# A change to a kernel

A Trainium2 kernel in raw Bass. Each change is traced through the code before it is run; then its result is given, and at the end why.

## The inputs

From the reference program:

~~~python
D_MODEL = 2048
BATCH = 1
SEQ = 256
DEPTH = 1
GLA_W = 3 * D_MODEL // 8
MLSTM_W = 3 * D_MODEL // 8
SGU_W = D_MODEL - GLA_W - MLSTM_W
GLA_HEADS = 4
GLA_DV = GLA_W // GLA_HEADS
GLA_DK = GLA_DV // 2
GLA_GATE_RANK = 16
GLA_GATE_TAU = 16.0
MLSTM_HEADS = 4
MLSTM_DV = MLSTM_W // MLSTM_HEADS
MLSTM_DK = MLSTM_DV // 2
CONV_WIDTH = 4
SGU_GROUPS = 4
SGU_CH = SGU_W // SGU_GROUPS
SGU_BLOCK = 128
REC_CHUNK = 64
D_FF = -(-8 * D_MODEL // 768) * 256
EPS = 1e-6
kernel_name = "hymba_style_gla_mlstm_gmlp_hybrid"
_drawn_inputs = setup_inputs
def setup_inputs(seed: int = 0) -> dict:
    key = jax.random.key(seed)
    ks = jax.random.split(key, 20)
    L, D = DEPTH, D_MODEL
    nrm = lambda k, shape, scale: jax.random.normal(k, shape, jnp.float32) * scale
    p = sum(_proj_sizes())
    gk = GLA_HEADS * GLA_DK
    mk = MLSTM_HEADS * MLSTM_DK
    return {
        "x": nrm(ks[0], (BATCH, SEQ, D), 1.0),
        "norm_mix": 1.0 + nrm(ks[1], (L, D), 0.1),
        "w_in": nrm(ks[2], (L, D, p), D ** -0.5),
        "gla_a2": nrm(ks[3], (L, GLA_GATE_RANK, gk), GLA_GATE_RANK ** -0.5),
        "gla_ab": nrm(ks[4], (L, gk), 0.1),
        "gla_norm": 1.0 + nrm(ks[5], (L, GLA_W), 0.1),
        "ml_conv": nrm(ks[6], (L, CONV_WIDTH, 2 * mk), CONV_WIDTH ** -0.5),
        "ml_ib": nrm(ks[7], (L, MLSTM_HEADS), 0.1),
        "ml_fb": 3.0 + 3.0 * jax.random.uniform(ks[8], (L, MLSTM_HEADS), jnp.float32),
        "ml_norm": 1.0 + nrm(ks[9], (L, MLSTM_W), 0.1),
        "sgu_ln_g": 1.0 + nrm(ks[10], (L, SGU_W), 0.1),
        "sgu_ln_b": nrm(ks[11], (L, SGU_W), 0.1),
        "sgu_w": nrm(ks[12], (L, SGU_GROUPS, SGU_BLOCK, SGU_BLOCK), SGU_BLOCK ** -0.5),
        "sgu_b": 1.0 + nrm(ks[13], (L, SGU_GROUPS, SGU_BLOCK), 0.1),
        "w_out": nrm(ks[14], (L, D, D), D ** -0.5),
        "norm_ffn": 1.0 + nrm(ks[15], (L, D), 0.1),
        "w_gu": nrm(ks[16], (L, D, 2 * D_FF), D ** -0.5),
        "w_down": nrm(ks[17], (L, D_FF, D), D_FF ** -0.5),
        "norm_final": 1.0 + nrm(ks[18], (D,), 0.1),
    }
def setup_inputs(seed=0):
    import zlib
    import numpy as np
    out = dict(_drawn_inputs(seed))
    spreads = {}
    factors = {'gla_ab': 3.929, 'ml_ib': 64.0, 'sgu_ln_b': 2.737}
    for name, (base, spread) in spreads.items():
        noise = np.random.default_rng([zlib.crc32(name.encode()), seed]).standard_normal(out[name].shape)
        drawn = base * np.exp(spread * noise) if base else spread * noise
        out[name] = __import__('jax').numpy.asarray(drawn.astype(out[name].dtype))
    for name, factor in factors.items():
        out[name] = (out[name] * factor).astype(out[name].dtype)
    return out
~~~

## The kernel

This version passes the check below. Parts that the changes do not touch are left out, as marked.

~~~python
from contextlib import ExitStack
import concourse.bass as bass
from concourse import mybir
F32 = mybir.dt.float32
F32R = mybir.dt.float32r
I8 = mybir.dt.int8
ALU = mybir.AluOpType
ACT = mybir.ActivationFunctionType
AX_X = mybir.AxisListType.X
P = 128
D = 2048
T = 256
NB = T // P
H = 4
DV = 192
DK = 96
AW = H * DV
CW = D - 2 * AW
RANK = 16
TAU = 16.0
FF = 5632
EPS = 1e-6
KC = D // P
FC = FF // P
GW = 512
UC = 2
R = 4
# ... lines 28 to 30 left out
MQ, MK, MV, MO, MI, MF = 2320, 2704, 3088, 3856, 4624, 4628
SU, SV = 4632, 5144
IN_GROUPS = [(GQ, GW, 0), (GW, GW, GW), (2048, 272, 2048), (1024, GW, 1024), (1536, GW, 1536),
             (MQ, GW, MQ), (MQ + GW, GW, MQ + GW), (MO + GW, 264, MO + GW),
             (SV, GW, 0), (SU, GW, MQ), (MQ + 1024, GW, MQ + 1024), (MO, GW, MO)]
TOKW = 4632
UPG = KC // UC
UPD = FC // UC
NG_IN, NG_OUT, NG_FF, NG_DN = len(IN_GROUPS), D // GW, FF // GW, D // GW
U_OUT = NG_IN * UPG
U_FF = U_OUT + NG_OUT * UPG
U_DN = U_FF + NG_FF * 2 * UPG
FF_SUMMED = 3
FF_ORDER = [("gate", 3, 0, 0), ("gate", 4, 1, 1), ("gate", 5, 2, 2), ("seven", 0, 3, 3), ("gate", 6, 5, 7), ("gate", 7, 6, 8),
            ("seven", 1, 7, 9), ("up", 3, 9, 13), ("seven", 2, 10, 14)] + [("up", k, 8 + k, 14 + k) for k in range(4, UPG)]
FF_SLOTS = 22
FF_BASE = U_FF + 2 * UPG - FF_SLOTS
SEVEN_END = {k: v + 4 for kind, k, _i, v in FF_ORDER if kind == "seven"}
FF_SLOT_OF = {i - R: i - R for i in range(R)}
# ... lines 50 to 53 left out
def lin(j, m, c=0):
    p, o = j
    return o * m + c if p is None else p * (2 * m) + (o * m + c)
def ring(j, v):
    return (v + 2 * ((j[1] - 1) % 2)) % R
V_DN = FF_BASE + FF_SLOTS * NG_FF
MIX_A, MIX_C, MIX_B = [0, 1, 2], [6, 7], [3, 4, 5]
LEVEL_AT, AT_O_A, AT_OT_A = 38, 70, 82
AT_IF, AT_RAW, AT_AM, AT_MB = 66, 74, 78, 87
CONV_AT = [79, 84, 88, 93]
AT_V, AT_U, AT_LN, AT_MIXED, AT_OT_C = 76, 87, (83, 85), 88, 93
AT_TANH, AT_SC, AT_O_B, AT_OT_B, AT_MO = 95, 96, 99, 103, 100
MIXED_A, MIXED_C, MIXED_B = 6, 10, 16
WARM, WARM_X, WARM_W = 5, 1, 4
X_PARTS = [(0, 256), (256, 256), (512, 512), (1024, 512), (1536, 512)]
X_AHEAD = {1: (1,), 2: (2,), 4: (3, 4)}
X_AT = {0: 0, 1: 1, 2: 2, 4: 3, 6: 4}
LAST = 3
OUT_ORDER = [(n, k) for n in (0, 1) for k in MIX_A + MIX_C] + [(n, k) for n in (0, 1) for k in MIX_B] \
    + [(n, k) for n in (2, 3) for k in range(UPG)]
OUT_DONE = [U_OUT + max(i for i, (m, _k) in enumerate(OUT_ORDER) if m == n) + 1 for n in range(NG_OUT)]
SUMMED = 9
def down_order():
    out, q, v = [], U_DN, V_DN
    odd = [1, 3, 5, 7, 9, 11, 13, 15, 17, 19]
    for half in range(2):
        lead = odd[:2] if half == 0 else []
        between = odd[len(lead):len(lead) + SUMMED - 1]
        rest = sorted(set(range(UPD)) - set(range(0, 2 * SUMMED, 2)) - set(lead) - set(between))
        groups = [("pair", k) for k in lead]
        for i in range(SUMMED):
            groups.append(("seven", 2 * i))
            if i < SUMMED - 1:
                groups.append(("pair", between[i]))
        alone = (2, LAST)[half]
        groups += [("pair", k) for k in rest[:-alone]]
        groups += [("left", k) for k in rest[-alone:]] + [("right", k) for k in rest[-alone:]]
        for kind, k in groups:
            out.append((kind, half, k, q, v))
            q += 2 if kind in ("pair", "seven") else 1
            v += {"pair": 2, "seven": 4}.get(kind, 1)
    return out, v
DOWN, V_END = down_order()
SLOT_OF = {}
for _kind, _half, _k, _q, _v in DOWN:
    SLOT_OF[_q] = _v
    if _kind in ("pair", "seven"):
        SLOT_OF[_q + 1] = _v + 1
LAST_SEVEN = [max(i for i, d in enumerate(DOWN) if d[0] == "seven" and d[1] == h) for h in range(2)]
FIRST_RIGHT = [i for i, d in enumerate(DOWN) if d[1] == 1][0]
SPLIT = [(0, 5), (5, 7), (7, SUMMED)]
SPLIT_AT = [1, 5, 9]
OUT_AT = [112, 116, 123]
OUT_T_AT = [111, 115, 122]
def hybrid_layer(nc, x, norm_mix, w_in, gla_a2, gla_ab, gla_norm, ml_conv, ml_ib, ml_fb, ml_norm,
                 sgu_ln_g, sgu_ln_b, sgu_w, sgu_b, w_out, norm_ffn, w_gu, w_down, norm_final, out):
    ctx = ExitStack()
    with ctx:
        def sb(name, shape, dt=F32, where=None, align=32):
            return (where or ctx).enter_context(nc.sbuf_tensor(name, shape, dt, align_bytes=align))
        sems = {}
        def sem(name):
            if name not in sems:
                sems[name] = ctx.enter_context(nc.semaphore(name))
            return sems[name]
        ident = sb("ident", [P, P])
        cols = sb("cols", [P, 36])
        stat = sb("stat", [P, 96])
        ss_x, ms_x, rs_x = stat[:, 0:2], stat[:, 2:4], stat[:, 4:6]
        ss_h, ms_h, rs_h = stat[:, 6:14], stat[:, 14:16], stat[:, 16:18]
        ss_f, ms_f, rs_f = stat[:, 22:30], stat[:, 30:32], stat[:, 32:34]
        ss_a, ms_a, rs_a = stat[:, 34:42], stat[:, 42:50], stat[:, 50:58]
        minus_half = stat[:, 58:66]
        bn_c = stat[:, 66:78]
        mv_c = stat[:, 78:82]
        rs_c = stat[:, 82:84]
        tot_h, tot_f = stat[:, 84:86], stat[:, 86:88]
        stat_b = sb("stat_b", [P, 80])
        aT = stat_b[:, 0:8]
        mT = stat_b[:, 8:16]
        maxT = stat_b[:, 16:24]
# ... lines 135 to 145 left out
        s_hi = sb("s_hi", [P, 10, 4, P], F32R)
        nf_row = sb("nf_row", [P, D])
        junk_f = sb("junk_f", [P, 2 * GW])
        resid = ExitStack()
        x1 = sb("x1", [P, NB, D], where=resid)
        resid.close()
        ff_sum = sb("ff_sum", [P, 2, UC, GW])
        ff_hi = sb("ff_hi", [P, UC, 4, P], F32R)
        ff_lo = sb("ff_lo", [P, UC, 4, P], F32R)
        x1_kept = nc.dram_tensor("x1_kept", (T, D), F32, kind="Internal").ap()
# ... lines 156 to 192 left out
        rowsB = mixT_rows[0:H + 32, P:P + DK]
        x1f = x1[:, :, :].rearrange("p b n -> p (b n)")
        gn_row, mn_row = x1f[:, 0:AW], x1f[:, AW:2 * AW]
        lng_row, lnb_row = x1f[:, 1536:2048], x1f[:, 2048:2560]
# ... lines 197 to 202 left out
        PAD = T + 4
        def a21(t, g0, g1):
            return t[:, 0:4 * SUMMED, :].rearrange("p (g c) t -> p g c t", c=4)[:, g0:g1, 0, P:2 * P]
        def summands(g0, g1):
            return ((s_hi[:, g0:g1, 0:2, :], s_lo[:, g0:g1, :, :], s_32[:, g0:g1, :, :]),
                    (s_hi[:, g0:g1, 2, :], a21(actT_hi, g0, g1), a21(actT_hi32, g0, g1)),
                    (s_hi[:, g0:g1, 3, :], a21(actT_lo, g0, g1), a21(actT_lo32, g0, g1)))
        third_hi, third_lo, third_32 = (t[:, FC - 4:FC - 2, :] for t in (actT_hi, actT_lo, actT_lo32))
        def gl_u(b):
            return tok[:, b, GG:GG + GW]
        def gl_v(b):
            return tok[:, b, GV:GV + GW]
# ... lines 215 to 218 left out
        acc = ctx.enter_context(nc.psum_tensor("acc", [P, 4, GW], F32))
        mx = ctx.enter_context(nc.psum_tensor("mx", [P, 4, GW], F32))
        loaded = [sem(f"w_loaded{s}") for s in range(R)]
        hi_ready, lo_ready, unit_used = sem("w_hi_ready"), sem("w_lo_ready"), sem("unit_used")
        def weights(w, row0, c0, width):
            return w[row0:row0 + UC * P, bass.ds(c0, width)].rearrange("(k p) n -> p k n", p=P)
        block = ctx.enter_context(nc.Block())
        @block.sync
        def _(sp):
            def load(w, u, slot, row0, c0, width, first=False):
                if not first:
                    sp.wait_ge(lo_ready, u - R + 1)
                sp.dma_start(raw[:, slot, 0:UC * width].rearrange("p (k n) -> p k n", k=UC),
                             weights(w, row0, c0, width)).then_inc(loaded[slot], 16)
            def load_x(b, part):
                c0, width = X_PARTS[part]
                sp.dma_start(xin[:, b, c0:c0 + width],
                             x[b * P:(b + 1) * P, c0:c0 + width]).then_inc(sem(f"x_loaded{b}{part}"), 16)
# ... lines 237 to 254 left out
            def load_ff(j, k, i, up):
                sp.wait_ge(lo_ready, j * FF_SLOTS + (FF_BASE + FF_SLOT_OF[i - R] + 1))
                sp.dma_start(raw[:, i % R, :].rearrange("p (k n) -> p k n", k=UC),
                             weights(w_gu, k * UC * P, j * GW + (FF if up else 0), GW)).then_inc(loaded[i % R], 16)
# ... lines 259 to 265 left out
            def load_down(n, k, q):
                sp.wait_ge(lo_ready, SLOT_OF.get(q - R, V_DN + q - R - U_DN) + 1)
                sp.dma_start(raw[:, q % R, :].rearrange("p (k n) -> p k n", k=UC),
                             weights(w_down, k * UC * P, n * GW, GW)).then_inc(loaded[q % R], 16)
# ... lines 270 to 275 left out
            def store(b, q):
                sp.dma_start(out[b * P:(b + 1) * P, q * GW:(q + 1) * GW],
                             x1[:, b, q * GW:(q + 1) * GW]).then_inc(sem("y_stored"), 16)
            for q in range(2):
                sp.wait_ge(sem("y0_by_dve"), q + 1)
# ... lines 281 to 292 left out
        def _(pool):
            chain = [0]
            def link(ins):
                chain[0] += 1
                ins.then_inc(sem("pool_chain"), 1)
                pool.wait_ge(sem("pool_chain"), chain[0])
            def rsqrt_mean(dst, tmp, total, n, eps, done):
                link(pool.tensor_scalar(tmp, total, 1.0 / n, eps, ALU.mult, ALU.add))
                pool.tensor_tensor(dst, tmp, minus_half[:, 0:dst.shape[1]], ALU.pow).then_inc(done, 1)
# ... lines 302 to 311 left out
            for dst, src in ((a2[:, :], gla_a2), (ib_fb[:, 0:1], ml_ib.rearrange("(h a) -> h a", a=1)),
                             (ib_fb[:, 1:2], ml_fb.rearrange("(h a) -> h a", a=1)),
                             (gn_row, gla_norm.partition_broadcast(P)), (mn_row, ml_norm.partition_broadcast(P)),
                             (lng_row, sgu_ln_g.partition_broadcast(P)), (lnb_row, sgu_ln_b.partition_broadcast(P))):
                pool.dma_start(dst, src).then_inc(sem("small_loaded"), 16)
            pool.memset(ones[:, :], 1.0).then_inc(sem("consts"), 1)
# ... lines 318 to 333 left out
            pool.memset(scA[:, :, :], 0.0).then_inc(sem("consts"), 1)
            pool.memset(scB[:, :, :], 0.0).then_inc(sem("consts"), 1)
            pool.memset(g_k, 0.0).then_inc(sem("consts"), 1)
            pool.wait_ge(sem("sguw_loaded"), 16)
            pool.affine_select(out=sguw, in_=sguw, compare_op=ALU.is_ge, fill=0.0, base=0,
                               pattern=[[0, H], [-1, P]], channel_multiplier=1).then_inc(sem("sguw_tril"), 1)
            pool.wait_ge(sem("gla_squared"), NB * H)
            rsqrt_mean(rs_a, ms_a, ss_a, DV, EPS, sem("rs_a_ready"))
            pool.wait_ge(sem("bn_ready"), NB)
            rsqrt_mean(rs_c, mv_c.rearrange("p (b k) -> p b k", b=NB)[:, :, 1],
                       mv_c.rearrange("p (b k) -> p b k", b=NB)[:, :, 1], 1, 4 * EPS, sem("rs_c_ready"))
            pool.wait_ge(sem("ml_exp"), 2)
            pool.affine_select(out=scA[:, :, 0:P], in_=scA[:, :, 0:P], compare_op=ALU.is_ge, fill=0.0, base=0,
                               pattern=[[0, H], [1, P]], channel_multiplier=-1).then_inc(sem("ml_causal"), 1)
            pool.affine_select(out=scB[:, :, :], in_=scB[:, :, :], compare_op=ALU.is_ge, fill=0.0, base=0,
                               pattern=[[0, H], [1, P]], channel_multiplier=-1).then_inc(sem("ml_causal"), 1)
            pool.wait_ge(sem("ms_b_ready"), 1)
            rsqrt_mean(rs_b, ms_b, ms_b, 1, EPS, sem("rs_b_ready"))
            pool.wait_ge(sem("mix_lo"), MIXED_B)
            for b in range(NB):
                pool.dma_start(x1[:, b, :], x[b * P:(b + 1) * P, :]).then_inc(sem("x_again"), 16)
            pool.wait_ge(sem("tot_h_ready"), 1)
            rsqrt_mean(rs_h, ms_h, tot_h, D, EPS, sem("rs_h_ready"))
            pool.wait_ge(sem("residual_added"), 2 * NG_OUT)
            for b in range(NB):
                pool.dma_start(x1_kept[b * P:(b + 1) * P, :], x1[:, b, :]).then_inc(sem("x1_stored"), 16)
            pool.wait_ge(unit_used, V_DN)
            pool.wait_ge(sem("gate_used"), 2 * NG_FF)
            pool.wait_ge(sem("up_folded"), 2 * (NG_FF - 1))
            pool.wait_ge(sem("x1_stored"), 16 * NB)
            for b in range(NB):
                pool.dma_start(x1[:, b, :], x1_kept[b * P:(b + 1) * P, :]).then_inc(sem("x1_back"), 16)
            pool.dma_start(nf_row[:, :], norm_final.partition_broadcast(P)).then_inc(sem("nf_loaded"), 16)
            for b in range(NB):
                pool.wait_ge(sem("ms_f_ready"), b + 1)
                pool.tensor_tensor(rs_f[:, b:b + 1], ms_f[:, b:b + 1], minus_half[:, 0:1], ALU.pow)\
                    .then_inc(sem("rs_f_ready"), 1)
        @block.scalar
        def _(act):
            act.dma_start(xin[:, 1, 0:X_PARTS[0][1]], x[P:2 * P, 0:X_PARTS[0][1]]).then_inc(sem("x_loaded10"), 16)
            act.wait_ge(sem("ident_ready"), 1)
            act.activation(stat[:, 88:89], ident[:, 0:1], ACT.Copy).then_inc(sem("table_warm"), 1)
            def high(u, slot, width, uses, fresh=False):
                act.wait_ge(loaded[slot], uses)
                if not fresh:
                    act.wait_ge(unit_used, u - R + 1)
                act.activation(w_hi[:, slot, 0:UC * width], raw[:, slot, 0:UC * width], ACT.Copy)\
                   .then_inc(hi_ready, 1)
            def transposed_high(bank, c, dst, scale, done):
                for i in range(2):
                    act.activation(dst[:, c + i, :], mx[:, bank, i * T:(i + 1) * T], ACT.Copy, scale=scale(c + i))\
                       .then_inc(done, 1)
            def mix_high(batch, bank, c):
                act.wait_ge(sem("mixT_psum"), batch + 1)
                transposed_high(bank, c, mixT_hi, lambda _c: 0.5, sem("mix_hi"))
            def evacuate(g):
                _c0, width, at = IN_GROUPS[g]
                act.wait_ge(unit_used, (g + 1) * UPG)
                if g == 0:
                    act.wait_ge(sem("rs_x_ready"), 1)
                    act.wait_ge(sem("hT_lo_ready"), KC)
                if g == 8:
                    act.wait_ge(sem("gla_gate"), NB)
                if g == 9:
                    act.wait_ge(sem("ml_raw_psum"), 1)
                for b in range(NB):
                    act.activation(tok[:, b, at:at + width], acc[:, (g % 2) * 2 + b, 0:width], ACT.Copy,
                                   scale=rs_x[:, b:b + 1]).then_inc(sem("in_out"), 1)
            def softplus(buf, done):
                act.activation(buf, buf, ACT.Exp, scale=-1.0).then_inc(done, 1)
                act.wait_ge(done, 1)
                act.activation(buf, buf, ACT.Ln, bias=1.0).then_inc(done, 1)
            def squares(start, v0, ss, done):
                act.wait_ge(start, 1)
                for b in range(NB):
                    for h in range(H):
                        act.activation(tok[:, b, v0 + h * DV:v0 + (h + 1) * DV],
                                       mx[:, 2 * b + h // 2, (h % 2) * DV:(h % 2 + 1) * DV], ACT.Square,
                                       accum_out=ss[:, b * H + h:b * H + h + 1]).then_inc(done, 1)
            def out_squares(n):
                for b in range(NB):
                    act.wait_ge(sem("residual_added"), 2 * n + b + 1)
                    act.activation(scA[:, 0:2, :].rearrange("p h t -> p (h t)"), x1[:, b, n * GW:(n + 1) * GW],
                                   ACT.Square, accum_out=ss_h[:, b * NG_OUT + n:b * NG_OUT + n + 1])\
                       .then_inc(sem("h_squared"), 1)
                    act.wait_ge(sem("h_squared"), 2 * n + b + 1)
            def out_high(n):
                act.wait_ge(sem("x1T_psum"), n + 1)
                for i in range(2):
                    transposed_high((n % 2) * 2 + i, 4 * n + 2 * i, hT_hi, lambda c: cols[:, KC + c:KC + c + 1],
                                    sem("h2T_hi_ready"))
# ... lines 425 to 435 left out
            for u in range(UPG, U_FF):
# ... lines 437 to 485 left out
                if u == AT_TANH:
                    act.wait_ge(sem("ml_conv_done"), 8)
                    act.activation(gwork[:, 0:H * T], qTf, ACT.Tanh, scale=0.5).then_inc(sem("ml_tanh"), 1)
                    act.activation(gwork[:, H * T:2 * H * T], kTf, ACT.Tanh, scale=0.5).then_inc(sem("ml_tanh"), 1)
                for at, n_in, buf, col, name in ((AT_V, 18, gl_v, 0, "v"), (AT_U, 20, gl_u, MQ, "u")):
                    if u == at:
                        act.wait_ge(sem("in_out"), n_in)
                        act.wait_ge(sem("gla_squared"), NB * H)
# ... lines 494 to 498 left out
                    for b in range(NB):
                        if u == at + 3 + b:
                            act.wait_ge(sem(f"gelu_arg_{name}"), b + 1)
                            act.activation(buf(b), buf(b), ACT.Tanh, scale=GELU_C0).then_inc(sem(f"gelu_tanh_{name}"), 1)
# ... lines 503 to 524 left out
            def gate_silu(used, gates_read=None):
                act.wait_ge(unit_used, used)
                if gates_read is not None:
                    act.wait_ge(sem("act_ready"), gates_read)
                for b in range(NB):
                    act.activation(gate_s[:, b, :], acc[:, b, :], ACT.Silu, scale=rs_h[:, b:b + 1])\
                       .then_inc(sem("gate_used"), 1)
            def act_high(groups, c, kept=None):
                act.wait_ge(sem("actT_psum"), groups)
                act.activation(actT_hi[:, bass.ds(c, 4), :].rearrange("p c t -> p (c t)"),
                               mx[:, 0:2, :].rearrange("p k n -> p (k n)"), ACT.Copy).then_inc(sem("act_hi"), 1)
                if kept is not None:
                    act.activation(actT_lo32[:, bass.ds(kept, 1), P:2 * P].rearrange("p c t -> p (c t)"), mx[:, 0, P:2 * P],
                                   ACT.Copy).then_inc(sem("a21_kept"), 1)
# ... lines 539 to 554 left out
            def ff_high(j, i, v, c0=0):
                act.wait_ge(loaded[i % R], lin(j, 16 * 2 * UPG // R, 16 * ((U_FF + i) // R + 1)))
                act.wait_ge(unit_used, lin(j, FF_SLOTS, FF_BASE + v - R + 1))
                act.activation(w_hi[:, ring(j, v), c0:UC * GW], raw[:, i % R, c0:UC * GW], ACT.Copy).then_inc(hi_ready, 1)
            def ff_sum_high(j, d, v, made):
                act.wait_ge(sem("ff_w_sums"), lin(j, 2 * FF_SUMMED, made - 2 * FF_SUMMED))
                act.wait_ge(unit_used, lin(j, FF_SLOTS, FF_BASE + v - R + 1))
                act.activation(w_hi[:, ring(j, v), :], ff_sum[:, d, :, :].rearrange("p k n -> p (k n)"), ACT.Copy)\
                   .then_inc(hi_ready, 1)
            def gate_up(j, summed=True):
                for kind, k, i, v in FF_ORDER:
                    if kind == "up" and k == 7:
                        act.wait_ge(unit_used, lin(j, FF_SLOTS, FF_BASE + SEVEN_END[2]))
                        act.wait_ge(lo_ready, lin(j, FF_SLOTS, FF_BASE + SEVEN_END[2]))
                        act.activation(ff_sum[:, 0, 0, :], mx[:, 2, :], ACT.Copy).then_inc(sem("p1_kept"), 1)
# ... lines 570 to 584 left out
            def down_square(n, b):
                act.wait_ge(sem("residual_added"), 2 * NG_OUT + 2 * n + b + 1)
                act.activation(junk_f[:, 0:GW], x1[:, b, n * GW:(n + 1) * GW], ACT.Square,
                               accum_out=ss_f[:, b * NG_DN + n:b * NG_DN + n + 1]).then_inc(sem("f_squared"), 1)
                act.wait_ge(sem("f_squared"), 2 * n + b + 1)
            def down_squares(n):
                for b in range(NB):
                    down_square(n, b)
            def down_high(v, q, c0=0):
                act.wait_ge(loaded[q % R], 16 * (q // R + 1))
                act.wait_ge(unit_used, v - R + 1)
                act.activation(w_hi[:, v % R, c0:UC * GW], raw[:, q % R, c0:UC * GW], ACT.Copy).then_inc(hi_ready, 1)
            def sum_high(v, src, made):
                act.wait_ge(sem("w_sums"), made)
                act.wait_ge(unit_used, v - R + 1)
                act.activation(w_hi[:, v % R, :], src[:, :, :].rearrange("p k n -> p (k n)"), ACT.Copy).then_inc(hi_ready, 1)
            def summand_high(g0, g1):
                act.wait_ge(unit_used, V_DN)
                act.wait_ge(sem("act_lo"), NG_FF - 1)
                for hi, _lo, s in summands(g0, g1):
                    act.activation(hi, s, ACT.Copy).then_inc(sem("s_hi_ready"), 1)
# ... lines 606 to 623 left out
            def scaled(b, q, done):
                y = x1[:, b, q * GW:(q + 1) * GW]
                act.activation(y, y, ACT.Copy, scale=rs_f[:, b:b + 1]).then_inc(done, 1)
# ... lines 627 to 635 left out
            act.wait_ge(sem("y1_by_act"), 2)
            act.dma_start(out[P:2 * P, 3 * GW:4 * GW], x1[:, 1, 3 * GW:4 * GW]).then_inc(sem("y_stored"), 16)
        @block.vector
        def _(dve):
            chain = [0]
            def step(ins):
                chain[0] += 1
                ins.then_inc(sem("dve_chain"), 1)
            def settle():
                dve.wait_ge(sem("dve_chain"), chain[0])
            def low(u, slot, width):
                dve.wait_ge(hi_ready, u + 1)
                dve.tensor_tensor(w_lo[:, slot, 0:UC * width], raw[:, slot, 0:UC * width],
                                  w_hi[:, slot, 0:UC * width].bitcast(F32), ALU.subtract).then_inc(lo_ready, 1)
            def transposed_low(bank, c, hi, lo, scale, done):
                for i in range(2):
                    dve.scalar_tensor_tensor(out=lo[:, c + i, :], in0=mx[:, bank, i * T:(i + 1) * T], scalar=scale(c + i),
                                             in1=hi[:, c + i, :].bitcast(F32), op0=ALU.mult, op1=ALU.subtract)\
                       .then_inc(done, 1)
            def mix_low(batch, bank, c):
                dve.wait_ge(sem("mix_hi"), 2 * (batch + 1))
                transposed_low(bank, c, mixT_hi, mixT_lo, lambda _c: 0.5, sem("mix_lo"))
# ... lines 658 to 663 left out
            def gla_logsig():
                dve.wait_ge(sem("gla_pre_psum"), 1)
                dve.wait_ge(sem("rowsT_read"), 2)
                for h in range(H):
                    step(dve.tensor_scalar(cum[:, h, :], mx[0:DK, 2 + h // 2, (h % 2) * T:(h % 2 + 1) * T],
                                           cols96[:, h:h + 1], None, ALU.add))
                settle()
                step(dve.tensor_scalar(g_tmp, cumf, 0.0, None, ALU.min))
                settle()
                dve.scalar_tensor_tensor(out=g_dif, in0=g_tmp, scalar=-2.0, in1=cumf, op0=ALU.mult, op1=ALU.add)\
                   .then_inc(sem("gla_abs"), 1)
            def gla_cumulate():
                dve.wait_ge(sem("gla_sp"), 2)
                dve.wait_ge(sem("consts"), 5)
                step(dve.tensor_tensor(g_tmp, g_tmp, g_dif, ALU.subtract))
                settle()
                for h in range(H):
                    step(dve.tensor_tensor_scan(cum[:, h, :], ones[0:DK, :], g_tmp[:, h * T:(h + 1) * T], 0.0,
                                                ALU.mult, ALU.add))
                settle()
# ... lines 684 to 696 left out
            def gla_products(i):
                half = P >> i
                dve.wait_ge(sem("gla_decay"), i + 1)
                if i > 0:
                    dve.wait_ge(sem("gla_lev_psum"), i + 1)
                d, q, k, g = (t.rearrange("p (n a r) -> p n a r", a=2, r=half) for t in (g_dif, qTf, kTf, g_k))
                dve.tensor_tensor(g_q.rearrange("p (n r) -> p n r", r=half), q[:, :, 1, :], d[:, :, 1, :], ALU.mult)\
                   .then_inc(sem("gla_prod"), 1)
                dve.tensor_tensor(g[:, :, 0, :], k[:, :, 0, :], d[:, :, 0, :], ALU.mult).then_inc(sem("gla_prod"), 1)
# ... lines 706 to 718 left out
            def out_add(n):
                dve.wait_ge(unit_used, OUT_DONE[n])
                dve.wait_ge(sem("x_again"), 16 * NB)
                for b in range(NB):
                    dst = x1[:, b, n * GW:(n + 1) * GW]
                    dve.tensor_tensor(dst, acc[:, 2 * (n % 2) + b, :], dst, ALU.add).then_inc(sem("residual_added"), 1)
            def out_low(n):
                for i in range(2):
                    dve.wait_ge(sem("h2T_hi_ready"), 4 * n + 2 * i + 2)
                    transposed_low((n % 2) * 2 + i, 4 * n + 2 * i, hT_hi, hT_lo, lambda c: cols[:, KC + c:KC + c + 1],
                                   sem("h2T_lo_ready"))
# ... lines 730 to 935 left out
            def up_part(b):
                return up_s[:, b, :]
            def activate_folded(groups, used):
                for b in range(NB):
# ... lines 940 to 942 left out
                    else:
                        dve.wait_ge(unit_used, used)
                    dve.tensor_tensor(up_part(b), acc[:, 2 + b, :], up_part(b), ALU.add).then_inc(sem("up_whole"), 1)
                    if b == 0:
# ... lines 947 to 952 left out
            def activate(used, gates_done):
                dve.wait_ge(unit_used, used)
                dve.wait_ge(sem("gate_used"), gates_done)
                for b in range(NB):
                    dve.scalar_tensor_tensor(out=act_tok[:, b, :], in0=acc[:, 2 + b, :], scalar=rs_h[:, b:b + 1],
                                             in1=gate_s[:, b, :], op0=ALU.mult, op1=ALU.mult)\
                       .then_inc(sem("act_ready"), 1)
            def act_low(groups, c):
                dve.wait_ge(sem("act_hi"), groups)
                d = bass.ds(c, 4)
                dve.tensor_tensor(actT_lo[:, d, :].rearrange("p c t -> p (c t)"), mx[:, 0:2, :].rearrange("p k n -> p (k n)"),
                                  actT_hi[:, d, :].rearrange("p c t -> p (c t)").bitcast(F32), ALU.subtract)\
                   .then_inc(sem("act_lo"), 1)
# ... lines 966 to 1018 left out
            def ff_summands_low():
                dve.wait_ge(sem("ff_hi_ready"), 1)
                flat = ff_hi[:, :, :, :].rearrange("p k s n -> p (k s n)").bitcast(F32)
                dve.tensor_tensor(ff_lo[:, :, :, :].rearrange("p k s n -> p (k s n)"),
                                  ff_sum[:, 1, :, :].rearrange("p k n -> p (k n)"), flat, ALU.subtract)\
                   .then_inc(sem("ff_lo_ready"), 1)
                dve.wait_ge(sem("ff_hi_ready"), 2)
                dve.tensor_tensor(third_lo.rearrange("p c t -> p (c t)"), third_32.rearrange("p c t -> p (c t)"),
                                  third_hi.rearrange("p c t -> p (c t)").bitcast(F32), ALU.subtract)\
                   .then_inc(sem("ff_lo_ready"), 1)
# ... lines 1029 to 1044 left out
            def ff_low(j, i, v, c0=0):
                dve.wait_ge(hi_ready, lin(j, FF_SLOTS, FF_BASE + v + 1))
                dve.tensor_tensor(w_lo[:, ring(j, v), c0:UC * GW], raw[:, i % R, c0:UC * GW],
                                  w_hi[:, ring(j, v), c0:UC * GW].bitcast(F32), ALU.subtract).then_inc(lo_ready, 1)
            def ff_sum_low(j, d, v):
                dve.wait_ge(hi_ready, lin(j, FF_SLOTS, FF_BASE + v + 1))
                dve.tensor_tensor(w_lo[:, ring(j, v), :], ff_sum[:, d, :, :].rearrange("p k n -> p (k n)"),
                                  w_hi[:, ring(j, v), :].bitcast(F32), ALU.subtract).then_inc(lo_ready, 1)
# ... lines 1053 to 1073 left out
            def fold_gate(j):
                dve.wait_ge(unit_used, lin(j, FF_SLOTS, FF_BASE + SEVEN_END[2]))
                dve.wait_ge(sem("p1_kept"), lin(j, 1))
                dve.tensor_tensor(t6, mx[:, 3, :], p1, ALU.add).then_inc(sem("t6_made"), 1)
                dve.tensor_tensor(acc[:, 0, :], acc[:, 0, :], p1, ALU.add).then_inc(sem("gate_folded"), 1)
                dve.wait_ge(sem("t6_made"), lin(j, 1))
                dve.tensor_tensor(t7, mx[:, 1, :], t6, ALU.add).then_inc(sem("t7_made"), 1)
                dve.wait_ge(sem("t7_made"), lin(j, 1))
                dve.tensor_tensor(acc[:, 1, :], acc[:, 1, :], t7, ALU.add).then_inc(sem("gate_folded"), 1)
            def fold_up(j):
                dve.wait_ge(sem("act_ready"), lin(j, 2))
                dve.tensor_tensor(up_part(0), mx[:, 0, :], t6, ALU.add).then_inc(sem("up_folded"), 1)
                dve.tensor_tensor(up_part(1), mx[:, 0, :], t7, ALU.add).then_inc(sem("up_folded"), 1)
# ... lines 1087 to 1093 left out
                            act_low(lin(j, 1), lin(j, 4, -4))
                    if kind == "up" and k == 6:
                        fold_gate(j)
                    ff_low(j, i, v)
                    if kind == "seven":
                        ff_low(j, i + 1, v + 1, GW)
                        ff_sum_low(j, 0, v + 2)
                        ff_sum_low(j, 1, v + 3)
                    if kind == "gate" and k == 4:
                        if opening:
                            activate(FF_SLOTS + FF_BASE, 2)
                        else:
                            activate_folded(lin(j, 1, -1), lin(j, FF_SLOTS, FF_BASE))
                    if kind == "up" and k == 7:
                        fold_up(j)
            first_gate_up()
            gate_up((None, 1), True)
            with dve.Fori(1, NG_FF // 2) as p:
                gate_up((p, 0))
                gate_up((p, 1))
            gate_up((None, NG_FF - 1), summed=False)
            def down_add(n, b, used):
                if n == NG_DN - 1 and b == 0:
                    dve.wait_ge(sem("last_block0"), 1)
                else:
                    dve.wait_ge(unit_used, used)
                dst = x1[:, b, n * GW:(n + 1) * GW]
                dve.tensor_tensor(dst, acc[:, 2 * (n % 2) + b, :], dst, ALU.add).then_inc(sem("residual_added"), 1)
            def norm_row(n, b):
                dve.wait_ge(sem("f_squared"), 2 * n + b + 1)
                dve.wait_ge(sem("nf_loaded"), 16)
                y = x1[:, b, n * GW:(n + 1) * GW]
                dve.scalar_tensor_tensor(out=y, in0=y, scalar=float(D) ** 0.5, in1=nf_row[:, n * GW:(n + 1) * GW],
                                         op0=ALU.mult, op1=ALU.mult).then_inc(sem("nf_times"), 1)
            def down_low(v, q, c0=0):
                dve.wait_ge(hi_ready, v + 1)
                dve.tensor_tensor(w_lo[:, v % R, c0:UC * GW], raw[:, q % R, c0:UC * GW],
                                  w_hi[:, v % R, c0:UC * GW].bitcast(F32), ALU.subtract).then_inc(lo_ready, 1)
            def sum_low(v, src):
                dve.wait_ge(hi_ready, v + 1)
                dve.tensor_tensor(w_lo[:, v % R, :], src[:, :, :].rearrange("p k n -> p (k n)"),
                                  w_hi[:, v % R, :].bitcast(F32), ALU.subtract).then_inc(lo_ready, 1)
            def weight_sums(q, made, earlier):
                a = q % R
                if earlier is None:
                    dve.wait_ge(sem("act_ready"), 2 * NG_FF)
                else:
                    dve.wait_ge(lo_ready, earlier + 4)
                dve.wait_ge(loaded[a], 16 * (q // R + 1))
                dve.wait_ge(loaded[a + 1], 16 * (q // R + 1))
                dve.tensor_tensor(gate_s[:, :, :], raw[:, a + 1, :].rearrange("p (k n) -> p k n", k=UC),
                                  raw[:, a:a + 2, 0:GW], ALU.subtract).then_inc(sem("w_sums"), 1)
                dve.wait_ge(sem("actT_psum"), NG_FF)
                dve.wait_ge(sem("w_sums"), made - 1)
                step(dve.tensor_tensor(act_tok[:, 0, :], raw[:, a + 1, GW:2 * GW], gate_s[:, 0, :], ALU.subtract))
                settle()
                dve.tensor_tensor(act_tok[:, 1, :], raw[:, a, GW:2 * GW], act_tok[:, 0, :], ALU.subtract)\
                   .then_inc(sem("w_sums"), 1)
            def summand_low(batch):
                for i, (hi, lo, s) in enumerate(summands(*SPLIT[batch])):
                    dve.wait_ge(sem("s_hi_ready"), 3 * batch + i + 1)
                    dve.tensor_tensor(lo, s, hi.bitcast(F32), ALU.subtract).then_inc(sem("s_lo_ready"), 1)
            def folded_parts(half):
                x = [[x1[:, b, (2 * half + i) * GW:(2 * half + i + 1) * GW] for i in range(2)] for b in range(NB)]
                return x, gate_s[:, 0, :], gate_s[:, 1, :]
            def fold_banks(half, used):
                p1, p5, p6, p7 = (mx[:, i, :] for i in range(4))
                x, t6, t7 = folded_parts(half)
                dve.wait_ge(unit_used, used)
                dve.wait_ge(sem("x1_back"), 16 * NB)
                step(dve.tensor_copy(t6, p6))
                step(dve.tensor_tensor(x[0][0], p1, x[0][0], ALU.add))
                step(dve.tensor_tensor(x[0][1], p5, x[0][1], ALU.add))
                step(dve.tensor_tensor(x[1][1], p5, x[1][1], ALU.add))
                settle()
                step(dve.tensor_tensor(t6, p1, t6, ALU.add))
                settle()
                dve.tensor_tensor(t7, p7, t6, ALU.add).then_inc(sem("folded"), 1)
            def fold_sums(half):
                x, t6, t7 = folded_parts(half)
                dve.wait_ge(sem("folded"), half + 1)
                step(dve.tensor_tensor(x[0][1], x[0][1], t6, ALU.add))
                step(dve.tensor_tensor(x[1][0], x[1][0], t7, ALU.add))
                step(dve.tensor_tensor(x[1][1], x[1][1], t7, ALU.add))
                settle()
            sevens, earlier = 0, None
            for i, (kind, half, k, q, v) in enumerate(DOWN):
                if kind == "seven":
                    sevens += 1
                    if sevens > 1:
                        weight_sums(q, 2 * sevens, earlier)
                    earlier = v
                down_low(v, q)
                if kind == "pair":
                    if i == 1:
                        activate_folded(NG_FF - 1, V_DN)
                    down_low(v + 1, q + 1)
                if kind == "seven":
                    if i == FIRST_RIGHT:
                        for b in range(NB):
# ... lines 1194 to 1221 left out
            for b in range(NB):
# ... lines 1223 to 1230 left out
                for q in range(2):
                    y = x1[:, b, q * GW:(q + 1) * GW]
                    dve.tensor_scalar(y, y, rs_f[:, b:b + 1], None, ALU.mult).then_inc(sem(f"y{b}_by_dve"), 1)
        @block.tensor
        def _(pe):
            def transpose(dst, src, n):
                return pe.transpose(dst, src, ident[0:n, 0:n])
            def unit_block(b, slot, width, hi, lo, c, bank, first, last):
                for i in range(UC):
                    o = acc[:, bank + b, 0:width]
                    tb = slice(b * P, (b + 1) * P)
                    wh, wl = (w[:, slot, i * width:(i + 1) * width] for w in (w_hi, w_lo))
                    pe.matmul(o, hi[:, c + i, tb], wh, start=first and i == 0, stop=False)
                    pe.matmul(o, hi[:, c + i, tb], wl, start=False, stop=False)
                    ins = pe.matmul(o, lo[:, c + i, tb], wh, start=False, stop=last and i == UC - 1)
                return ins
            def unit(u, slot, *rest):
                pe.wait_ge(lo_ready, u + 1)
                for b in range(NB):
                    ins = unit_block(b, slot, *rest)
                ins.then_inc(unit_used, 1)
            def opening_unit(u):
                slot, tbs = u % R, [slice(b * P, (b + 1) * P) for b in range(NB)]
# ... lines 1254 to 1268 left out
                for i in range(UC):
                    c = UC * u + i
                    for b, tb in enumerate(tbs):
                        ins = pe.matmul(acc[:, b, :], hT_hi[:, c, tb], w_lo[:, slot, i * GW:(i + 1) * GW],
                                        start=False, stop=c == KC - 1)
                ins.then_inc(unit_used, 1)
            pe.wait_ge(sem("ident_ready"), 1)
            def x_transposed(b):
                if b >= 4:
                    pe.wait_ge(sem("hT_lo_ready"), 2 * (b - 3))
                for t in range(NB):
                    if b in X_AT:
                        pe.wait_ge(sem(f"x_loaded{t}{X_AT[b]}"), 16)
                    for i in range(2):
                        c = 2 * b + i
                        ins = transpose(mx[:, b % 4, i * T + t * P:i * T + (t + 1) * P], xin[:, t, c * P:(c + 1) * P], P)
                ins.then_inc(sem("xT_psum"), 1)
            def keep_warm(n):
                for _ in range(n):
                    pe.matmul(acc[:, 3, 0:P], ident[:, :], ident[:, :], start=True, stop=True)
# ... lines 1289 to 1294 left out
            def heads_transposed(q0, k0, done):
                for s, c0 in enumerate((q0, k0)):
                    for h in range(H):
                        for b in range(NB):
                            ins = transpose(mx[0:DK, 2 * s + h // 2, (h % 2) * T + b * P:(h % 2) * T + (b + 1) * P],
                                            tok[:, b, c0 + h * DK:c0 + (h + 1) * DK], P)
                ins.then_inc(done, 1)
            def scores(q, k, bank):
                for b in range(NB):
                    for h in range(H):
                        at = slice(h * T + b * P, h * T + (b + 1) * P)
                        ins = pe.matmul(mx[:, bank + b, h * P:(h + 1) * P], k[:, at], q[:, at], start=True, stop=True)
                return ins
            def attend(v0, with_den):
# ... lines 1309 to 1320 left out
            def mixed_transposed(banks, columns):
                for bank, c0 in zip(banks, columns):
                    for i in range(2):
                        for b in range(NB):
                            ins = transpose(mx[:, bank, i * T + b * P:i * T + (b + 1) * P],
                                            tok[:, b, c0 + i * P:c0 + (i + 1) * P], P)
                    ins.then_inc(sem("mixT_psum"), 1)
            def x1_transposed(n):
                pe.wait_ge(sem("residual_added"), 2 * (n + 1))
                if n < 2:
                    pe.wait_ge(sem("mix_lo"), MIXED_B)
                else:
                    pe.wait_ge(sem("h2T_lo_ready"), 4 * (n - 1))
                for i in range(4):
                    for b in range(NB):
                        c = 4 * n + i
                        ins = transpose(mx[:, (n % 2) * 2 + i // 2, (i % 2) * T + b * P:(i % 2) * T + (b + 1) * P],
                                        x1[:, b, c * P:(c + 1) * P], P)
                ins.then_inc(sem("x1T_psum"), 1)
            for u in range(U_FF):
# ... lines 1341 to 1476 left out
            def act_transposed(ready, banks_read=None):
                pe.wait_ge(sem("act_ready"), ready)
                if banks_read is not None:
                    pe.wait_ge(sem("act_lo"), banks_read)
                for i in range(4):
                    for b in range(NB):
                        ins = transpose(mx[:, i // 2, (i % 2) * T + b * P:(i % 2) * T + (b + 1) * P],
                                        act_tok[:, b, i * P:(i + 1) * P], P)
                ins.then_inc(sem("actT_psum"), 1)
            def first_gate_up():
                for k in range(2 * UPG):
                    if k == 0:
                        pe.wait_ge(sem("residual_added"), 2 * (NG_OUT - 1))
                    if k == UPG:
                        pe.wait_ge(sem("residual_added"), 2 * NG_OUT)
                    if k < UPG:
                        pe.wait_ge(sem("h2T_lo_ready"), UC * (k + 1))
                    unit(U_FF + k, k % R, GW, hT_hi, hT_lo, UC * (k % UPG), 2 * (k // UPG), k % UPG == 0, k % UPG == UPG - 1)
                    if k == 2:
                        x1_transposed(NG_OUT - 1)
            def ff_product(o, a, w, first, last):
                pe.matmul(o, a[0], w[0], start=first, stop=False)
                pe.matmul(o, a[0], w[1], start=False, stop=False)
                return pe.matmul(o, a[1], w[0], start=False, stop=last)
            def ff_seven(j, k, v):
                def w(d, i):
                    return tuple(t[:, ring(j, v + d), i * GW:(i + 1) * GW] for t in (w_hi, w_lo))
# ... lines 1504 to 1512 left out
                ff_product(mx[:, 2, :], a11, w(0, 0), first, last)
                ff_product(acc[:, 0, :], a12_, w(0, 1), False, last).then_inc(unit_used, 1)
                pe.wait_ge(lo_ready, lin(j, FF_SLOTS, FF_BASE + v + 2))
                ff_product(acc[:, 2, :], s4, w(1, 1), first, False).then_inc(unit_used, 1)
                pe.wait_ge(lo_ready, lin(j, FF_SLOTS, FF_BASE + v + 3))
                if k == 0:
                    pe.wait_ge(sem("act_lo"), lin(j, 1))
                ff_product(mx[:, 0, :], s1, w(2, 0), first, last)
                ff_product(mx[:, 1, :], s3, w(2, 1), first, last).then_inc(unit_used, 1)
                pe.wait_ge(lo_ready, lin(j, FF_SLOTS, FF_BASE + v + 4))
                ff_product(mx[:, 3, :], s2, w(3, 0), first, last)
                ff_product(acc[:, 1, :], a22_, w(3, 1), False, last).then_inc(unit_used, 1)
            def ff_unit(j, k, v, up):
                pe.wait_ge(lo_ready, lin(j, FF_SLOTS, FF_BASE + v + 1))
                for b in range(NB):
                    for c in range(UC):
                        a = [t[:, UC * k + c, b * P:(b + 1) * P] for t in (hT_hi, hT_lo)]
                        w = [t[:, ring(j, v), c * GW:(c + 1) * GW] for t in (w_hi, w_lo)]
                        ins = ff_product(acc[:, 2 * up + b, :], a, w, (not up or b == 1) and k == FF_SUMMED and c == 0,
                                         up and k == UPG - 1 and c == UC - 1)
                    if up and k == UPG - 1 and b == 0:
                        ins.then_inc(sem("up_block0"), 1)
                ins.then_inc(unit_used, 1)
            def gate_up(j, opening=False):
                for kind, k, _i, v in FF_ORDER:
                    if v == 0:
                        pe.wait_ge(sem("gate_used"), lin(j, 2))
                    if kind == "seven":
                        if opening and k == 0:
                            pe.wait_ge(sem("ff_lo_ready"), 2)
                        ff_seven(j, k, v)
                    else:
                        ff_unit(j, k, v, kind == "up")
                    if v == 0:
                        act_transposed(lin(j, 2), None if opening else lin(j, 1, -1))
# ... lines 1548 to 1554 left out
            def product(bank, a, w, half, last):
                first = (half, bank) not in opened
                opened.add((half, bank))
                o = (acc if bank < 4 else mx)[:, bank % 4, :]
                pe.matmul(o, a[0], w[0], start=first, stop=False)
                pe.matmul(o, a[0], w[1], start=False, stop=False)
                return pe.matmul(o, a[1], w[0], start=False, stop=last)
            def down_unit(v, k, half, right, last):
                pe.wait_ge(lo_ready, v + 1)
                for b in range(NB):
                    for i in range(UC):
                        a = [t[:, UC * k + i, b * P:(b + 1) * P] for t in (actT_hi, actT_lo)]
                        w = [t[:, v % R, i * GW:(i + 1) * GW] for t in (w_hi, w_lo)]
                        ins = product(2 * right + b, a, w, half, last and i == UC - 1)
                ins.then_inc(unit_used, 1)
            def down_seven(v, k, half, last, first):
                g = k // 2
# ... lines 1572 to 1575 left out
                def w(slot, i):
                    return w_hi[:, slot % R, i * GW:(i + 1) * GW], w_lo[:, slot % R, i * GW:(i + 1) * GW]
# ... lines 1578 to 1584 left out
                if first and half == 1:
                    pe.wait_ge(sem("residual_added"), 2 * NG_OUT + 1)
                product(0, a12_, w(v, 1), half, False).then_inc(unit_used, 1)
                pe.wait_ge(lo_ready, v + 2)
                if first and half == 1:
                    pe.wait_ge(sem("residual_added"), 2 * NG_OUT + 3)
                product(2, s4, w(v + 1, 1), half, False).then_inc(unit_used, 1)
                pe.wait_ge(lo_ready, v + 3)
                product(5, s1, w(v + 2, 0), half, last)
                product(7, s3, w(v + 2, 1), half, last).then_inc(unit_used, 1)
                pe.wait_ge(lo_ready, v + 4)
                product(6, s2, w(v + 3, 0), half, last)
                product(1, a22_, w(v + 3, 1), half, False).then_inc(unit_used, 1)
            pe.wait_ge(sem("act_lo"), NG_FF - 1)
            pe.wait_ge(sem("gate_used"), 2 * NG_FF)
# ... lines 1600 to 1617 left out
            for b in range(NB):
                for k in range(UPD - LAST, UPD):
# ... lines 1620 to 1623 left out
                    if b == 1:
                        ins.then_inc(unit_used, 1)
                if b == 0:
                    ins.then_inc(sem("last_block0"), 1)
_INS = ['x', 'norm_mix', 'w_in', 'gla_a2', 'gla_ab', 'gla_norm', 'ml_conv', 'ml_ib', 'ml_fb', 'ml_norm',
        'sgu_ln_g', 'sgu_ln_b', 'sgu_w', 'sgu_b', 'w_out', 'norm_ffn', 'w_gu', 'w_down', 'norm_final']
def kernel(**inputs):
# ... lines 1631 to 1635 left out
    for name in _INS:
# ... lines 1637 to 1640 left out
        args.append(nc.dram_tensor(f"in_{name}", a.shape, mybir.dt.from_np(a.dtype), kind="ExternalInput").ap())
    out = nc.dram_tensor("y", (T, D), F32, kind="ExternalOutput").ap()
# ... lines 1643 to 1646 left out
~~~

## The check

Each version is built for the chip and then run in the instruction-level simulator with its race detector on. The run must end, and the outputs must be finite and agree with the reference within bounds. A version can fail by a data race, a semaphore race, a deadlock, NaN or inf, wrong values, a read of memory that it has not written, or a refusal by the build. The simulator fills memory that was never written with NaN and refuses most reads of bytes that still belong to an earlier tile. The race detector takes semaphore waits and drains, with what follows from them, as order. Queue order serves between TensorE's matmuls and transposes, except in the row-tile case below; on another engine it does not order a compute instruction's write after an earlier compute instruction's read, whatever the distance. It also counts as data races, when nothing orders them, two engines on one PSUM bank and 32-partition quadrant, reads included; two matmuls from different row tiles of one tiling mode into one bank and quadrant; and two Pool instructions in which different Q7 cores both read or both write the same 16 partitions, the cores being counted from each operand's start partition. A wait on an engine's compute instruction covers its earlier compute instructions. Most reads of SBUF or PSUM bytes last written under another tensor's name are refused, padding included.

## Change 1, to the kernel above

~~~diff
--- before.py
+++ after.py
@@ -101,6 +101,7 @@
         SLOT_OF[_q + 1] = _v + 1
 LAST_SEVEN = [max(i for i, d in enumerate(DOWN) if d[0] == "seven" and d[1] == h) for h in range(2)]
 FIRST_RIGHT = [i for i, d in enumerate(DOWN) if d[1] == 1][0]
+BACK_AT = [V_DN + at for at in (17, 29, 67, 77, 87, 97)]
 SPLIT = [(0, 5), (5, 7), (7, SUMMED)]
 SPLIT_AT = [1, 5, 9]
 OUT_AT = [112, 116, 123]
@@ -361,9 +362,15 @@
             pool.wait_ge(sem("gate_used"), 2 * NG_FF)
             pool.wait_ge(sem("up_folded"), 2 * (NG_FF - 1))
             pool.wait_ge(sem("x1_stored"), 16 * NB)
-            for b in range(NB):
-                pool.dma_start(x1[:, b, :], x1_kept[b * P:(b + 1) * P, :]).then_inc(sem("x1_back"), 16)
-            pool.dma_start(nf_row[:, :], norm_final.partition_broadcast(P)).then_inc(sem("nf_loaded"), 16)
+            for h in range(2):
+                for b in range(NB):
+                    pool.wait_ge(unit_used, BACK_AT[2 * h + b])
+                    pool.dma_start(x1[:, b, h * 2 * GW:(h + 1) * 2 * GW],
+                                   x1_kept[b * P:(b + 1) * P, h * 2 * GW:(h + 1) * 2 * GW]).then_inc(sem(f"x1_back{h}"), 16)
+            for n in range(2):
+                pool.wait_ge(unit_used, BACK_AT[4 + n])
+                pool.dma_start(nf_row[:, n * 2 * GW:(n + 1) * 2 * GW],
+                               norm_final[n * 2 * GW:(n + 1) * 2 * GW].partition_broadcast(P)).then_inc(sem(f"nf_loaded{n}"), 16)
             for b in range(NB):
                 pool.wait_ge(sem("ms_f_ready"), b + 1)
                 pool.tensor_tensor(rs_f[:, b:b + 1], ms_f[:, b:b + 1], minus_half[:, 0:1], ALU.pow)\
@@ -1121,7 +1128,7 @@
                 dve.tensor_tensor(dst, acc[:, 2 * (n % 2) + b, :], dst, ALU.add).then_inc(sem("residual_added"), 1)
             def norm_row(n, b):
                 dve.wait_ge(sem("f_squared"), 2 * n + b + 1)
-                dve.wait_ge(sem("nf_loaded"), 16)
+                dve.wait_ge(sem(f"nf_loaded{n // 2}"), 16)
                 y = x1[:, b, n * GW:(n + 1) * GW]
                 dve.scalar_tensor_tensor(out=y, in0=y, scalar=float(D) ** 0.5, in1=nf_row[:, n * GW:(n + 1) * GW],
                                          op0=ALU.mult, op1=ALU.mult).then_inc(sem("nf_times"), 1)
@@ -1160,7 +1167,7 @@
                 p1, p5, p6, p7 = (mx[:, i, :] for i in range(4))
                 x, t6, t7 = folded_parts(half)
                 dve.wait_ge(unit_used, used)
-                dve.wait_ge(sem("x1_back"), 16 * NB)
+                dve.wait_ge(sem(f"x1_back{half}"), 16 * NB)
                 step(dve.tensor_copy(t6, p6))
                 step(dve.tensor_tensor(x[0][0], p1, x[0][0], ALU.add))
                 step(dve.tensor_tensor(x[0][1], p5, x[0][1], ALU.add))
~~~

### Trace

1. The hunks. Hunk 1 adds `BACK_AT`, six thresholds on `unit_used`: V_DN+17, +29, +67, +77, +87, +97. Hunk 2 splits the Pool reload of `x1` (two DMAs of 2048 columns) into four of 1024, and the `nf_row` load into two; semaphores `x1_back0/1` and `nf_loaded0/1` replace `x1_back` and `nf_loaded`. Hunk 3 makes `norm_row` wait on `nf_loaded{n // 2}`. Hunk 4 makes `fold_banks` wait on `x1_back{half}`.

2. The thresholds need the schedule, so `down_order` is run by hand, with v as an offset from V_DN. FC = 44 and UPD = 22. Half 0: lead pairs 1 and 3 take v 0..3. Nine sevens with eight pairs (5..19) between them take 9·4 + 8·2 = 52, v 4..55. The rest is {18, 20, 21} with alone = 2: pair 18 takes 56..57, lefts 58..59, rights 60..61. Half 1 begins at 62. Its sevens and pairs take 62..113. The rest is {17, 18, 19, 20, 21} with alone = 3: pairs 114..117, lefts 118..120, rights 121..123. So V_END is V_DN+124, and every threshold is below it.

3. Does `unit_used` really pass through these values? Each `down_unit` ends with one `then_inc(unit_used, 1)`. `down_seven` prints four increments: after product 0, product 2, products 5/7, products 6/1. These are engine-attached increments from one engine, so the count rises by one per v slot. V_DN+17 means that slots 0..16 are finished. All increments come from PE, so no other increment can meet these waits; the question of a semaphore race on `unit_used` is closed.

4. Are the bytes free when the reload writes them? `resid.close()` releases `x1`, then `ff_sum` (2·2·512·4 = 8192 bytes), `ff_hi` and `ff_lo` (4096 each) are allocated, together the 16384 bytes of `x1`. The reload must therefore follow the last readers of the three. The existing waits remain in front: `unit_used` V_DN, `gate_used`, `up_folded`, and `x1_stored` at 16·NB. The new waits come after them in the Pool program and only postpone the DMAs. `x1_stored` = 32 also means that the DRAM copy has fully landed, which the Trainium skill's DMA page requires before a dependent DMA is issued. No ordering is removed.

5. Does the split cover the same bytes? For h = 0, b = 0..1, the columns are 0:1024 of `x1[:, b]` from the same columns of `x1_kept`. For h = 1 they are 1024:2048. Together that is all of both blocks, with each element named once. For `nf_row`, n = 0 writes 0:1024 and n = 1 writes 1024:2048 from matching slices of `norm_final`. The source is a 1-D slice broadcast over 128 partitions, as with the full vector; a source may repeat, and the destination is contiguous per partition. Both are DRAM-to-SBUF copies of fp32 with no cast.

6. Do consumers wait for the right half? `folded_parts(half)` takes columns (2·half+i)·512: half 0 gives 0:1024, half 1 gives 1024:2048. `fold_banks` waits for `x1_back{half}` at 16·NB = 32. Exactly two DMAs increment each name, 16 each, so 32 cannot be met while one is unfinished. Separate names keep the counts of the two halves apart. While DVE works on half 0, the later DMA writes columns 1024:2048, which are disjoint bytes.

7. `norm_row(n, b)` reads `nf_row[:, n*512:(n+1)*512]`. n = 0, 1 fall in 0:1024 under `nf_loaded0`; n = 2, 3 in 1024:2048 under `nf_loaded1`. Each has one DMA of 16, and the wait is 16. No read of unwritten bytes is found.

8. Can Pool now block something that PE needs? Take `fold_banks(0)`. It reads banks `mx` 0..3 of the finished sevens, whose last `last` product is in the seven at v 52..55, so its use value has to be at least V_DN+56 for complete sums. The call site is left out. Its reload needs V_DN+17 and V_DN+29, and DVE will already have issued the lows for slots up to 55, so PE reaches 29 without this fold. No cycle forms. Half 1: its last seven ends at 114; the reload needs 67 and 77. Slot 62 in PE waits on `residual_added` 9 and 11, which come from `down_add(0, 0)` and `down_add(1, 0)`; these touch first-half columns and need only `x1_back0`. That does not pass through the waits at 67 or 77.

9. The `nf_row` waits are tighter. `norm_row(0, b)` needs `unit_used` ≥ V_DN+87, so slot 86 must be finished, and DVE produces every `w_lo`. If DVE met `norm_row(0, b)` before issuing the low for slot 86, PE would starve and DVE would wait for ever. Slot 86 is the first of a seven (half 1: sevens start at 62, 68, 74, 80, 86), so `norm_row` for n = 0, 1 has to come after that `down_low`. The calls lie in the omitted lines 1194 to 1230. `down_add` for the left half is bound to `FIRST_RIGHT`, but nothing printed binds `norm_row` there. For n = 2, 3, `f_squared` follows the adds after the half-1 products (slots to 117 or more), so 97 is passed long before.

10. The Pool queue itself: after these loads Pool waits for `ms_f_ready`, which follows the sums of squares of all four column groups. That is late, and nothing that those sums need is queued behind it except `rs_f`. In front of the loads nothing new blocks: `rs_h` and the `x1_kept` stores precede. Two extra semaphore names are created lazily. Whether an omitted line still names `x1_back` or `nf_loaded` cannot be seen; the printed waits were both changed.

11. Weighing. Bytes, names and counts agree, and every DMA moves later behind unchanged guards, so races and stale reads are not expected. The riskiest new access is the delayed `nf_row` load read by `norm_row(0, b)`: its data is closed by `dve.wait_ge(sem(f"nf_loaded{n // 2}"), 16)`, while freedom from deadlock depends on an omitted call position after slot 86. The printed lines show no cycle; the forecast is a pass, with a hang as the residual risk.

Verdict before the run: it passes the check (chance of passing: 82 in 100).

### Result

The version passed the check. It also gave the right result on a Trainium2 chip.

## Why change 1 passed

A near version failed with a semaphore race:

~~~text
SemaphoreRace: DVE (I-4379) waits for semaphore $150 nf_loaded >= 16, which can be met by Pool (I-974) (incremented it to 16) and also by Pool (I-976) (incremented it to 32): on hardware the wait may pass after either.
~~~

From that version to this one:

~~~diff
--- before.py
+++ after.py
@@ -367,9 +367,9 @@
                     pool.wait_ge(unit_used, BACK_AT[2 * h + b])
                     pool.dma_start(x1[:, b, h * 2 * GW:(h + 1) * 2 * GW],
-                                   x1_kept[b * P:(b + 1) * P, h * 2 * GW:(h + 1) * 2 * GW]).then_inc(sem("x1_back"), 16)
+                                   x1_kept[b * P:(b + 1) * P, h * 2 * GW:(h + 1) * 2 * GW]).then_inc(sem(f"x1_back{h}"), 16)
             for n in range(2):
                 pool.wait_ge(unit_used, BACK_AT[4 + n])
                 pool.dma_start(nf_row[:, n * 2 * GW:(n + 1) * 2 * GW],
-                               norm_final[n * 2 * GW:(n + 1) * 2 * GW].partition_broadcast(P)).then_inc(sem("nf_loaded"), 16)
+                               norm_final[n * 2 * GW:(n + 1) * 2 * GW].partition_broadcast(P)).then_inc(sem(f"nf_loaded{n}"), 16)
             for b in range(NB):
                 pool.wait_ge(sem("ms_f_ready"), b + 1)
@@ -1129,5 +1129,5 @@
             def norm_row(n, b):
                 dve.wait_ge(sem("f_squared"), 2 * n + b + 1)
-                dve.wait_ge(sem("nf_loaded"), 16 * (n // 2 + 1))
+                dve.wait_ge(sem(f"nf_loaded{n // 2}"), 16)
                 y = x1[:, b, n * GW:(n + 1) * GW]
                 dve.scalar_tensor_tensor(out=y, in0=y, scalar=float(D) ** 0.5, in1=nf_row[:, n * GW:(n + 1) * GW],
@@ -1168,5 +1168,5 @@
                 x, t6, t7 = folded_parts(half)
                 dve.wait_ge(unit_used, used)
-                dve.wait_ge(sem("x1_back"), 16 * NB * (half + 1))
+                dve.wait_ge(sem(f"x1_back{half}"), 16 * NB)
                 step(dve.tensor_copy(t6, p6))
                 step(dve.tensor_tensor(x[0][0], p1, x[0][0], ALU.add))
~~~

The place most easily broken is the split of one load into two on a shared counter. Pool issues the two halves of `nf_row` with only `pool.wait_ge(unit_used, BACK_AT[4 + n])` between them, and that is a wait on TensorE progress, not on the first DMA's completion. Both can be in flight.

The near version incremented `nf_loaded` for both and waited for `16 * (n // 2 + 1)`. For n = 0 and 1 that is 16. The message says that I-974 raises the count to 16 and I-976 to 32, and that the wait may pass after either. The rule comes from the message. The DMA page supports it: each DMA adds its 16 in parts, so two in flight on one semaphore can meet a wait before the first has landed.

Here `sem(f"nf_loaded{n}")` has one DMA and a wait of 16, its total. `sem(f"x1_back{h}")` has two DMAs and a wait of `16 * NB` = 32, again its total, so nothing later can stand in. The near version's `x1_back` wait of 32 for half 0 out of a total of 64 is not named by the message. The half 1 loads wait for `unit_used` past slot 62, which waits for `residual_added` from `down_add(0, 0)`; that add needs the reloaded `x1`, so it should follow the half 0 wait in DVE's program, and the increments of half 1 then come after that wait and cannot race with it. In the kernel before the change, the printed waits on `x1_back` and `nf_loaded` already asked for the full total of each.

The trace in hindsight. Steps 6 and 7 decide it: "32 cannot be met while one is unfinished", and for `nf_row` "Each has one DMA of 16, and the wait is 16". Each wait asks for the full total of its own name.

Step 8 is false in a detail: "Slot 62 in PE waits on `residual_added` 9 and 11". The wait for 9 belongs to slot 62; the wait for 11 comes after slot 62's increment and `lo_ready` at `v + 2`, so it gates slot 63.

Steps 8 and 9 placed the calls of `fold_banks`, `down_add` and `norm_row` from left-out lines. The pass settles that doubt for the simulator and the chip run: no hang. It likewise settles step 10's doubt about leftover old names.

To carry over. When one load is split into several DMAs that can be in flight together, check that every wait asks for the full total of its semaphore, or that each increment it does not count is ordered after the wait or after the increments it counts; a wait on a partial total without that order needs a separate semaphore for each part.
